# A change to a kernel

A Trainium2 kernel in raw Bass. Each change is traced through the code before it is run; then its result is given, and at the end why.

## The inputs

From the reference program:

~~~python
D_MODEL = 1024
BATCH = 1
SEQ = 512
DEPTH = 2
DEC_BATCH = 8
DEC_SEQ = 8
PAST_LEN = 2048
PAGE_SIZE = 128
N_A_LAYERS = DEPTH // 2
N_B_LAYERS = DEPTH - N_A_LAYERS
A_EXPAND = 128
A_HEADS = D_MODEL // A_EXPAND
A_DK = A_EXPAND
A_DV = D_MODEL // A_HEADS
A_CHUNK = 64
B_HEADS = 16
B_HEAD_DIM = D_MODEL // B_HEADS
Q_BLOCK = 128
D_FF = ((8 * D_MODEL // 3 + 255) // 256) * 256
RMS_EPS = 1e-6
MASK_VALUE = -1e30
MIN_F = 1e-30
kernel_name = 'hgrn2_fox_yoco_step'
F32 = jnp.float32
_drawn_inputs = setup_inputs
def setup_inputs(seed: int = 0) -> dict:
    key = jax.random.key(seed)
    ks = jax.random.split(key, 24)
    n_pages = PAST_LEN // PAGE_SIZE
    n_used = DEC_BATCH * n_pages
    n_pool = (5 * n_used + 3) // 4
    res = (2 * DEPTH) ** -0.5
    sd = D_MODEL ** -0.5
    def nrm(k, shape, s):
        return s * jax.random.normal(k, shape, F32)
    def gain(k, shape):
        return 1.0 + 0.05 * jax.random.normal(k, shape, F32)
    page_table = jax.random.permutation(ks[6], n_pool)[:n_used].reshape(DEC_BATCH, n_pages).astype(jnp.int32)
    return {
        'x_prompt': nrm(ks[0], (BATCH, SEQ, D_MODEL), 1.0),
        'x_sample': nrm(ks[1], (DEC_BATCH, DEC_SEQ, D_MODEL), 1.0),
        'state_hgrn': nrm(ks[2], (N_A_LAYERS, DEC_BATCH, A_HEADS, A_DK, A_DV), 0.5),
        'cache_k': nrm(ks[3], (n_pool, PAGE_SIZE, B_HEADS, B_HEAD_DIM), 1.0),
        'cache_v': nrm(ks[4], (n_pool, PAGE_SIZE, B_HEADS, B_HEAD_DIM), 1.0),
        'cache_logf': jax.nn.log_sigmoid(3.0 + jax.random.normal(ks[5], (n_pool, PAGE_SIZE, B_HEADS), F32)),
        'page_table': page_table,
        'a_norm': gain(ks[7], (N_A_LAYERS, D_MODEL)),
        'a_w_in': nrm(ks[8], (N_A_LAYERS, D_MODEL, 2 * A_HEADS * A_DK + 2 * A_HEADS * A_DV), sd),
        'a_lb': nrm(ks[9], (N_A_LAYERS, A_HEADS * A_DK), 0.5),
        'a_onorm': gain(ks[10], (N_A_LAYERS, A_DV)),
        'a_w_out': nrm(ks[11], (N_A_LAYERS, A_HEADS * A_DV, D_MODEL), sd * res),
        'kv_norm': gain(ks[12], (D_MODEL,)),
        'w_kvf': nrm(ks[13], (D_MODEL, 2 * B_HEADS * B_HEAD_DIM + B_HEADS), sd),
        'b_f': 3.0 + nrm(ks[14], (B_HEADS,), 0.1),
        'k_norm': gain(ks[15], (B_HEAD_DIM,)),
        'b_norm': gain(ks[16], (N_B_LAYERS, D_MODEL)),
        'b_wq': nrm(ks[17], (N_B_LAYERS, D_MODEL, B_HEADS * B_HEAD_DIM), sd),
        'q_norm': gain(ks[18], (N_B_LAYERS, B_HEAD_DIM)),
        'b_wo': nrm(ks[19], (N_B_LAYERS, B_HEADS * B_HEAD_DIM, D_MODEL), sd * res),
        'ffn_norm': gain(ks[20], (DEPTH, D_MODEL)),
        'w_gate_up': nrm(ks[21], (DEPTH, D_MODEL, 2 * D_FF), sd),
        'w_down': nrm(ks[22], (DEPTH, D_FF, D_MODEL), (D_FF ** -0.5) * res),
    }
def setup_inputs(seed=0):
    import zlib
    import numpy as np
    out = dict(_drawn_inputs(seed))
    spreads = {}
    factors = {'cache_logf': 2.934, 'a_onorm': 3.198, 'b_norm': 8.0, 'q_norm': 8.0}
    for name, (base, spread) in spreads.items():
        noise = np.random.default_rng([zlib.crc32(name.encode()), seed]).standard_normal(out[name].shape)
        drawn = base * np.exp(spread * noise) if base else spread * noise
        out[name] = __import__('jax').numpy.asarray(drawn.astype(out[name].dtype))
    for name, factor in factors.items():
        out[name] = (out[name] * factor).astype(out[name].dtype)
    return out
~~~

## The kernel

This version passes the check below. Parts that the changes do not touch are left out, as marked.

~~~python
from contextlib import ExitStack
import numpy as np
import concourse.bass as bass
from concourse import mybir
F32 = mybir.dt.float32
F32R = mybir.dt.float32r
I32 = mybir.dt.int32
ACT = mybir.ActivationFunctionType
ALU = mybir.AluOpType
AX = mybir.AxisListType
P = 128
D = 1024
KD = D // P
SEQ = 512
NB, NQ = 8, 8
# ... lines 16 to 19 left out
BH, DH = 16, 64
FF = 2816
KF = FF // P
PAGES, PAGE = 16, 128
PAST = PAGES * PAGE
# ... lines 25 to 35 left out
def shape_constants():
# ... lines 37 to 39 left out
    c = {
# ... lines 41 to 43 left out
        "c_headmean": (i[:, None] // DH == i[None, :] // DH) / DH,
# ... lines 45 to 52 left out
        "c_rowhead": np.tile(np.repeat(i[:, None] // NQ % 2 == np.arange(2)[None, :], DH, axis=1), (1, 2)),
# ... lines 54 to 62 left out
class Core:
# ... lines 64 to 67 left out
    def page(self, sp, b, p):
        at = b * PAGES + p
# ... lines 70 to 217 left out
def hgrn_layer(k, gain, next_weights):
    nc, ps = k.nc, k.ps
# ... lines 220 to 230 left out
    with ExitStack() as st:
# ... lines 232 to 261 left out
        with nc.Block() as block:
# ... lines 263 to 304 left out
            def _(pe):
# ... lines 306 to 321 left out
                def tile(out, a, b):
                    return pe.matmul(out, a, b, start=True, stop=True, skip_group_check=True)
                def scores(h):
                    kk, qq = keys[:, h % 2], q[:, h % 2]
                    pe.wait_ge(e["decayed"], h + 1)
                    pe.wait_ge(e["evicted"], UNITS * h + V + 1)
                    if h > 0:
                        if turns[h] == 6:
                            pe.wait_ge(e["logged"], h)
                        else:
                            pe.wait_ge(first.raw, 4)
                        pe.wait_ge(e["keyrows"], h)
                        pe.wait_ge(e["squared"], h)
                    for c in range(4):
                        pe.transpose(ps[:, turns[h], c * P:(c + 1) * P], v[:, c * P:(c + 1) * P], k.ident[:])
                        pe.transpose(ps[:, turns[h] + 1, c * P:(c + 1) * P], kd[:, c * P:(c + 1) * P], k.ident[:])
                    pe.transpose(ps[0:NS, 4, 384:512], v[:, SEQ:T], k.ident[:])
                    pe.transpose(ps[0:NS, 3, 384:512], kd[:, SEQ:T], k.ident[:]).then_inc(e["turned"], 1)
                    pe.wait_ge(e["even"], h + 1)
                    if h > 0:
                        pe.wait_ge(e["attended"], h)
                        pe.wait_ge(e["placed"], h)
                    for a in range(4):
                        for l in range(DIAG + 1):
                            for c in range(4):
                                cols = slice(a * P + 32 * c, a * P + 32 * (c + 1))
                                left, right = (kk, qq) if l == DIAG else (x[l], x[l])
                                at = a % 2 * 192 + l * 32
                                tile(ps[rows(c), 2 + a // 2, at:at + 32], left[:, cols], right[:, cols])
                        for c in (0, 2):
                            s = a * P + 32 * c
                            tile(ps[rows(c), 4, a * 96:a * 96 + 32], x[5][:, s:s + 32], x[5][:, s + 32:s + 64])
                        for c in (0, 1):
                            s = a * P + 32 * c
                            tile(ps[rows(c), 4, a * 96 + 32:a * 96 + 96], x[6][:, s:s + 32], x[6][:, a * P + 64:(a + 1) * P])
                    for l in range(SLEVELS + 1):
                        for c in range(2):
                            cols = slice(SEQ + 32 * c, SEQ + 32 * (c + 1))
                            left, right = (kk, qq) if l == SLEVELS else (x[l], x[l])
                            mm = tile(ps[rows(c), 2, 384 + l * 32:384 + (l + 1) * 32], left[:, cols], right[:, cols])
                    mm.then_inc(e["scored"], 1)
# ... lines 363 to 372 left out
                def outputs(h):
# ... lines 374 to 382 left out
                    for b in range(NB):
                        for r in (slice(0, 64), slice(64, P)):
                            mm = pe.matmul(ps[r, 5, b * NQ:(b + 1) * NQ], s0[:, b, r], qd[:, h % 2, SEQ + b * NQ:SEQ + (b + 1) * NQ],
                                           start=False, stop=True, skip_group_check=True)
# ... lines 387 to 404 left out
                for p in range(H):
# ... lines 406 to 409 left out
                    if p >= 1:
                        scores(p - 1)
# ... lines 412 to 420 left out
                scores(H - 1)
# ... lines 422 to 561 left out
            def _(dve):
                STEPS = LEVELS + 1
                def lower_bound():
                    dve.wait_ge(first.late, 16 * len(k.late_loads))
                    dve.tensor_scalar(k.qn8[:], k.qn[:], DH ** -0.5, None, ALU.mult)
# ... lines 567 to 702 left out
class PastDecay:
    TURN, SUM, SPILL, FETCH, STORE, NEW, STORE_NEW, SHIFT = 7, 9, 3, 5, 14, 11, 14, 17
    PAGES_AT = 20
    def __init__(self, k, pages, shift):
        self.k, self.pages, self.shift = k, pages, shift
        self.shifted, self.spilled = (k.sem("pd_" + n) for n in ("shifted", "spilled"))
        self.pages_loaded, self.gather, self.newloaded = (k.sem("pd_" + n) for n in ("pages", "gathered", "newloaded"))
# ... lines 710 to 712 left out
    def load_pages(self, sp):
        k = self.k
        sp.dma_start(self.pages[:], k.w["page_table"].rearrange("b p -> (b p)").unsqueeze(1)).then_inc(self.pages_loaded, 16)
    def fetch(self, pool):
        pool.wait_ge(self.pages_loaded, 16)
        pool.indirect_dma_start(self.gathered, None, self.k.w["cache_logf"].rearrange("n t h -> n (t h)"),
                                bass.IndirectOffsetOnAxis(ap=self.pages[:, 0:1], axis=0)).then_inc(self.gather, 16)
    def room(self, st, x_at):
# ... lines 721 to 725 left out
        self.off, self.lnew = k.sb(st, "pd_off", [P, PAGES + 1]), k.sb(st, "pd_lnew", [P, NQ])
# ... lines 727 to 747 left out
    def load_shift(self, sp):
        sp.wait_ge(self.newstored, 32)
        for c in range(4):
            for a in range(2):
                at = a * DH + c * 2 * NQ
# ... lines 753 to 822 left out
    def pool_new(self, pool):
# ... lines 824 to 834 left out
        pool.wait_ge(self.offset, PAGES + 1)
        pool.tensor_scalar(self.cnew[:, 0, :], tile[:, at], self.off[:, PAGES:PAGES + 1], None, ALU.subtract).then_inc(self.cum, 1)
# ... lines 837 to 843 left out
class Pages:
# ... lines 845 to 847 left out
    def __init__(self, k):
# ... lines 849 to 853 left out
        while len(self.order) < 2 * NB * PAGES:
            if n < NB * PAGES:
                self.order += [("k", n), ("k", n + 1)] if n % 2 == 0 else []
            self.order += [("v", m) for m in self.mixed_at(n)]
            n += 1
        self.index = {page: l for l, page in enumerate(self.order)}
    def mixed_at(self, n):
        last, lag = NB * PAGES, self.LAG
        if n < last:
            return [n - lag] if n >= lag else []
        return [m for m in (last - lag + 2 * (n - last), last - lag + 2 * (n - last) + 1) if m < last]
    def add(self, homes):
        self.homes += homes
    def home(self, which, m):
        return self.homes[self.index[which, m] % self.HOMES]
    def done(self, which, m):
        l = self.index[which, m]
        return self.loaded[l % self.HOMES], (l // self.HOMES + 1) * 16
    def load(self, sp, l, number=None):
        which, m = self.order[l]
        if number is None:
            number = self.number(sp, l)
        sp.dma_start(self.homes[l % self.HOMES], self.caches[which][bass.ds(number, 1)].rearrange("o t n -> t (o n)")
                     ).then_inc(self.loaded[l % self.HOMES], 16)
    def number(self, sp, l):
        _, m = self.order[l]
        return self.k.page(sp, m // PAGES, m % PAGES)
def attention(k, kf, qf, vrows, oT, past, pages, row_stored, room):
    nc, ps = k.nc, k.ps
    e = {n: k.sem("at_" + n) for n in (
        "const", "fixed", "selected", "filled", "scored", "saved", "mx", "max", "exp", "sum", "inv", "queries", "tailed",
        "vnew", "mixed", "om", "rload", "newrows", "selloaded", "headed")}
    u = {n: k.sem("pa_" + n) for n in (
        "const", "rounded", "ones", "qhigh", "khigh", "qlow", "klow", "rows", "scored", "max", "exp", "inv", "scaled", "mixed", "done")}
    copied = {n: k.sem("at_copied_" + n) for n in ("act", "dve")}
    nextw = {n: k.sem("at_next_" + n) for n in ("loaded", "high", "low")}
    G, C, J = 4, 4, KD
    KSTEPS, LAST = NB * PAGES, NB * PAGES + 11
    RING, KSLOTS = 3, 4
    MIX_BANK, UNIT_BANK, OUT_BANK = 5, 6, 7
# ... lines 894 to 900 stand in the diff
        return PAGES * (c + 1) + (5 if c < NB - 1 else 2) + half
    mixed_last = {m // PAGES: n for n in range(LAST) for m in pages.mixed_at(n) if m % PAGES == PAGES - 1}
    def out_step(c):
        return mixed_last[c] + 1
    def unit_at(n, lag):
        j, i = divmod(n - lag - FIRST_UNIT, PAIR_STEPS)
        return U * j + i if 0 <= j < KD and i < U else None
    def mix_at(n):
        w = unit_at(n, MIX_LAG)
        return w // 2 if w is not None and w % 2 == 0 else None
    ring, ordinal = {}, {"act": {}, "dve": {}}
    def enter(entry, engine):
        ring[entry] = len(ring)
        ordinal[engine][ring[entry]] = len(ordinal[engine])
    for n in range(LAST + 2):
        if n < KSTEPS:
            enter(("key", n, 0), "act")
            enter(("key", n, 1), "dve")
# ... lines 919 to 926 stand in the diff
                    enter(("prob", c, 2 * half), "act")
                    enter(("prob", c, 2 * half + 1), "dve")
            if n == prob_step(c, 1):
                enter(("new", c), "dve")
# ... lines 931 to 936 stand in the diff
    def ring_bank(n):
        return ps[:, 2 + n % RING, :]
    def tile(c):
        return slice(TILE * c, TILE * (c + 1))
    at = [k.pages_at]
    def put(name, shape, dt=F32):
        size = 4
        for d in shape[1:]:
            size *= d
        first, at[0] = at[0], at[0] + (size + 31) // 32 * 32
        return nc.alloc_sbuf_tensor_at("at_" + name, shape, dt, offset=first)
    qa, ka = (put(n, [P, 2, SEQ], F32R) for n in ("qa", "ka"))
    qb, kb = (put(n, [DH + 4, 2, SEQ], F32R) for n in ("qb", "kb"))
    upr, upt = put("upr", [P, PR, SEQ]), put("upt", [P, PT, SEQ])
    assert at[0] >= k.pages_at + 4 * (2 * KF * P + D)
    causal_r, ident_r = put("causal_r", [P, P], F32R), put("ident_r", [P, P], F32R)
    unm, utot, uinv = (put(n, [P, U]) for n in ("unm", "utot", "uinv"))
    causal = upr[:, 0, 0:P]
    kt, pr, pp = put("kt", [P, KSLOTS, SEQ]), put("pr", [P, 2, PAST]), put("pp", [P, PAGES, P])
    qp = put("qp", [P, 2, J, TILE])
    rowr, sel, rowsel = put("rowr", [P, 2, SEQ], F32R), put("sel", [P, G, P]), put("rowsel", [P, G, P], F32R)
    rowl, rown = put("rowl", [2 * BH, P], F32R), put("rown", [2 * BH, NB, NQ], F32R)
    scausal, pickq, rowhead = put("scausal", [P, NQ]), put("pickq", [P, 2 * C * NQ]), put("rowhead", [P, VW])
    mx, tot, nm, total, inv = (put(n, [P, w]) for n, w in (("mx", G + 1), ("tot", 3), ("nm", 1), ("total", 1), ("inv", 2)))
    stail, ptail, om = put("stail", [P, NQ]), put("ptail", [P, NQ]), put("om", [P, VW])
    far = put("pages", [P, 2, D])
    assert at[0] <= nc.sbuf_top, (at[0], nc.sbuf_top)
    vn, ptt, headrow = room[0:NQ, 0:D], room[0:NQ, D:D + P], room[0:2 * BH, D + P:D + 2 * P]
    pages.add([far[:, 0, :], far[:, 1, :], vrows[:, 4, :]])
    assert len(pages.homes) == pages.HOMES
    sample = lambda flat: flat.rearrange("p (j n) -> p j n", j=KD)[:, :, SEQ:T]
    ks, qs = sample(kf), sample(qf)
    def packed(b, r):
        t = qp[DH * r:DH * (r + 1), b % 2]
        return bass.AP(t.tensor, t.offset + r * NQ, [list(t.ap[0]), [C * TILE + 2 * NQ, 2], [TILE, C], [1, NQ]])
    def query(b, r):
        return qs[DH * r:DH * (r + 1), :, b * NQ:(b + 1) * NQ].rearrange("p (a j) n -> p a j n", a=2)
    def pairs(rows, c):
# ... lines 975 to 979 left out
    with nc.Block() as block:
        @block.sync
        def _(sp):
            AHEAD = pages.HOMES // 2 + 2
            def page(l):
                number = pages.number(sp, l)
                if l >= pages.HOMES:
                    which, m = pages.order[l - pages.HOMES]
# ... lines 988 to 991 left out
                elif l == pages.HOMES - 1:
                    sp.wait_ge(row_stored, 128)
                pages.load(sp, l, number)
            def row(b):
                if b >= 2:
                    sp.wait_ge(e["scored"], PAGES * (b - 1))
                sp.dma_start(rowr[:, b % 2, :].bitcast(F32), k.neg_decay[b * BH:(b + 1) * BH].rearrange("h s (g n) -> (h s g) n", g=4)
                             ).then_inc(e["rload"], 16)
            def new_values(c):
                if c >= 1:
                    sp.wait_ge(e["mixed"], c * PAGES)
                sp.dma_start(vn, k.out["v_sample"][c].rearrange("q h d -> q (h d)")).then_inc(e["vnew"], 16)
            def unit_rows(j):
# ... lines 1005 to 1008 left out
                sp.dma_start(qb[DH + 2:DH + 4].bitcast(F32), k.cum_prompt[0:2, 2 * j:2 * j + 2]).then_inc(u["rows"], 16)
                sp.dma_start(kb[DH:DH + 2].bitcast(F32), k.cum_prompt[2:4, 2 * j:2 * j + 2]).then_inc(u["rows"], 16)
# ... lines 1011 to 1013 left out
            for l in range(pages.EARLY, pages.EARLY + 2):
# ... lines 1015 to 1017 left out
            for l in range(pages.EARLY + 2, pages.EARLY + 6):
# ... lines 1019 to 1025 left out
            for l in range(pages.EARLY + 6, pages.HOMES):
# ... lines 1027 to 1030 left out
            l = pages.HOMES
            for n in range(LAST + AHEAD):
                if n % PAGES == AHEAD + 1 and 2 <= n // PAGES + 1 < NB:
                    row(n // PAGES + 1)
# ... lines 1035 to 1039 left out
                while l < len(pages.order) and (l < pages.index["k", n // 2 * 2] if n < KSTEPS else True):
                    page(l)
                    l += 1
                    if n >= KSTEPS and pages.order[l - 1][1] % 2 == 1:
# ... lines 1044 to 1046 left out
        def _(pe):
# ... lines 1048 to 1050 left out
            def key(n, f):
                q, a = divmod(n, 2)
                if a == 0 and f == 0:
                    for p in range(2):
                        pe.wait_ge(*pages.done("k", 2 * q + p))
                x = ring["key", n, f]
                reuse(x)
                for i in range(2):
                    j = C * a + 2 * f + i
                    for p in range(2):
                        mm = pe.transpose(ring_bank(x)[:, (2 * i + p) * P:(2 * i + p + 1) * P],
                                          pages.home("k", 2 * q + p)[:, j * P:(j + 1) * P], k.ident[:])
                mm.then_inc(e["filled"], 1)
            def scores(n):
                b, group, a, half = n // PAGES, n // 4, n % 2, n // 2 % 2
                if n % 4 == 0 and group >= 2:
                    pe.wait_ge(e["saved"], group - 1)
                if n % PAGES == 0:
                    pe.wait_ge(e["queries"], 2 * b + 2)
                wait_copied(pe, ring["key", n, 0])
                wait_copied(pe, ring["key", n, 1])
                for c in range(C):
                    mm = pe.matmul(ps[tile(c), group % 2, half * 2 * P:(half + 1) * 2 * P], qp[:, b % 2, C * a + c, :],
                                   kt[:, (2 * n + c // 2) % KSLOTS, c % 2 * 2 * P:(c % 2 + 1) * 2 * P],
                                   start=n % 4 == 0, stop=False, skip_group_check=True)
                if n % 4 == 3:
                    if n % PAGES == 3:
                        pe.wait_ge(e["rload"], 16 * b + 16)
                        pe.wait_ge(e["selected"], 1)
                    mm = pe.matmul(ps[:, group % 2, :], rowsel[:, group % G, :], rowr[:, b % 2, :], start=False, stop=True,
                                   skip_group_check=True)
                mm.then_inc(e["scored"], 1)
            def tail(b):
                n = ring["tail", b]
                bank = ring_bank(n)
                reuse(n)
                if b == 0:
                    pe.wait_ge(e["const"], 48)
                    pe.wait_ge(e["newrows"], 32)
                    pe.wait_ge(e["fixed"], 2)
                pe.matmul(bank[:, 0:NQ], rowl[:], rown[:, b, :], start=True, stop=False, skip_group_check=True)
                pe.matmul(bank[:, 0:NQ], k.ident[:], scausal[:], start=False, stop=False, skip_group_check=True)
                for a in range(2):
                    for c in range(C):
                        mm = pe.matmul(bank[tile(c), 0:NQ], qp[:, b % 2, C * a + c, :], ks[:, C * a + c, b * NQ:(b + 1) * NQ],
                                       start=False, stop=a == 1, skip_group_check=True)
                mm.then_inc(e["filled"], 1)
# ... lines 1098 to 1108 left out
            def mix(m):
                c, p = divmod(m, PAGES)
                pe.wait_ge(*pages.done("v", m))
                if p == 0 and c > 0:
                    pe.wait_ge(e["om"], c)
                if p % 4 == 0:
                    wait_copied(pe, ring["prob", c, p // 4])
                rows = pages.home("v", m)
                for t in range(C):
                    out = ps[tile(t), MIX_BANK, 0:VW].rearrange("p (a n) -> p a n", a=2)
                    mm = pe.matmul(out, pp[:, p, tile(t)], pairs(rows, t), start=p == 0, stop=False, skip_group_check=True)
                if p == PAGES - 1:
                    wait_copied(pe, ring["new", c])
                    pe.wait_ge(e["vnew"], (c + 1) * 16)
                    for t in range(C):
                        out = ps[tile(t), MIX_BANK, 0:VW].rearrange("p (a n) -> p a n", a=2)
                        mm = pe.matmul(out, ptt[:, tile(t)], pairs(vn, t), start=False, stop=True, skip_group_check=True)
                mm.then_inc(e["mixed"], 1)
            def pick(c):
                n = ring["pick", c]
                pe.wait_ge(e["om"], c + 1)
                reuse(n)
                for a in range(2):
                    mm = pe.matmul(ring_bank(n)[:, a * C * NQ:(a + 1) * C * NQ], om[:, a * P:(a + 1) * P],
                                   pickq[:, a * C * NQ:(a + 1) * C * NQ], start=True, stop=True)
                mm.then_inc(e["filled"], 1)
            def unit_score(w):
                j, a, i = unit(w)
                n = width(w)
                if w == 0:
                    pe.wait_ge(u["rounded"], 2)
                if w % U == 0:
                    pe.wait_ge(u["rows"], 32 * j + 32)
                    pe.wait_ge(u["qhigh"], 4 * j + 4)
                    pe.wait_ge(u["khigh"], 4 * j + 4)
                    pe.wait_ge(u["qlow"], 2 * j + 2)
                    pe.wait_ge(u["klow"], 2 * j + 2)
                if w > 0:
                    pe.wait_ge(u["exp"], w)
                out = ps[:, UNIT_BANK, 0:n]
                pe.matmul(out, qa[:, a, i * P:(i + 1) * P], ka[:, a, 0:n], start=True, stop=False)
                pe.matmul(ps[:, UNIT_BANK, i * P:n], ident_r[:], causal_r[:], start=False, stop=False)
                pe.matmul(out, qb[:, a, i * P:(i + 1) * P], kb[:, a, 0:n], start=False, stop=True).then_inc(u["scored"], 1)
            def unit_turn(w):
                n = ring["unit", w]
                pe.wait_ge(u["scaled"], w + 1)
                reuse(n)
                for c in range(width(w) // P):
                    mm = pe.transpose(ring_bank(n)[:, c * P:(c + 1) * P], upr[:, w % PR, c * P:(c + 1) * P], k.ident[:])
                mm.then_inc(e["filled"], 1)
            def unit_mix(t):
                j, _, i = unit(2 * t)
                if i == 0 and j > 0:
                    pe.wait_ge(u["done"], j)
# ... lines 1163 to 1185 stand in the diff
                            probabilities(c, 2 * half)
# ... lines 1187 to 1199 stand in the diff
                x = ring["key", n, 0]
                act.wait_ge(e["filled"], x + 1)
                if n >= 2:
                    act.wait_ge(e["scored"], n - 1)
                act.activation(kt[:, 2 * n % KSLOTS, :], ring_bank(x), ACT.Copy).then_inc(copied["act"], 1)
            def save(group):
                b, g = divmod(group, G)
                act.wait_ge(e["scored"], 4 * group + 4)
                if b >= 2:
                    act.wait_ge(e["filled"], ring["prob", b - 2, g] + 1)
                act.activation(pr[:, b % 2, g * SEQ:(g + 1) * SEQ], ps[:, group % 2, :], ACT.Identity, bias=past.shift[:, b:b + 1]
                               ).then_inc(e["saved"], 1)
            def exponentials(c, half):
                if half == 0:
                    act.wait_ge(e["max"], c + 1)
                    if c > 0:
                        act.wait_ge(e["sum"], c)
                        act.wait_ge(e["filled"], ring["new", c - 1] + 1)
                    act.activation(ptail[:], stail[:], ACT.Exp, bias=nm[:, 0:1], accum_out=tot[:, 2:3]).then_inc(e["exp"], 1)
                rows = pr[:, c % 2, half * D:(half + 1) * D]
                act.activation(rows, rows, ACT.Exp, bias=nm[:, 0:1], accum_out=tot[:, half:half + 1]).then_inc(e["exp"], 1)
            def probability(c, g):
                n = ring["prob", c, g]
                act.wait_ge(e["filled"], n + 1)
                if c > 0:
                    act.wait_ge(e["mixed"], (c - 1) * PAGES + 4 * g + 4)
                act.activation(pp[:, 4 * g:4 * g + 4, :], ring_bank(n).rearrange("p (a n) -> p a n", a=4), ACT.Copy
                               ).then_inc(copied["act"], 1)
            def query_high(j):
                if j == 0:
                    act.wait_ge(row_stored, 128)
                else:
                    act.wait_ge(u["scored"], U * j)
                for a in range(2):
                    own = slice(DH * a, DH * (a + 1))
                    for out in (qa[own, a, :], qb[0:DH, a, :]):
                        act.activation(out, qf[own, j * T:j * T + SEQ], ACT.Copy).then_inc(u["qhigh"], 1)
            def unit_exponential(w):
                n = width(w)
                act.wait_ge(u["max"], w + 1)
                if w >= PR:
                    act.wait_ge(e["filled"], ring["unit", w - PR] + 1)
                if w >= U:
                    act.wait_ge(u["inv"], w - U + 1)
                act.activation(upr[:, w % PR, 0:n], ps[:, UNIT_BANK, 0:n], ACT.Exp, bias=unm[:, w % U:w % U + 1],
                               accum_out=utot[:, w % U:w % U + 1]).then_inc(u["exp"], 1)
            def unit_copy(w):
                n, x = width(w), ring["unit", w]
                act.wait_ge(e["filled"], x + 1)
                if w >= PT:
                    act.wait_ge(u["mixed"], (w - PT) // 2 + 1)
                act.activation(upt[:, 0, 0:n], ring_bank(x)[:, 0:n], ACT.Copy).then_inc(copied["act"], 1)
            def output(j):
                act.wait_ge(u["mixed"], 4 * j + 4)
                act.activation(oT[:, j * T:j * T + SEQ], ps[:, OUT_BANK, :], ACT.Copy).then_inc(u["done"], 1)
            act.wait_ge(past.shifted, 128)
            for n in range(LAST + 2):
                if n < KSTEPS:
                    key(n)
                if n == 0:
                    act.wait_ge(e["selloaded"], 16)
                    act.activation(rowsel[:], sel[:], ACT.Copy).then_inc(e["selected"], 1)
# ... lines 1262 to 1269 stand in the diff
                            exponentials(c, half)
                w = unit_at(n, 1)
                if w is not None:
                    unit_exponential(w)
                w = unit_at(n, TURN_LAG)
                if w is not None and w % 2 == 0:
                    unit_copy(w)
                for c in range(NB):
                    for half in range(2):
                        if n == prob_step(c, half):
                            probability(c, 2 * half)
                j, i = divmod(n - FIRST_UNIT, PAIR_STEPS)
                if i == OUT_LAG and 0 <= j < KD:
                    output(j)
                if n == FIRST_UNIT - 8:
                    query_high(0)
                    act.wait_ge(u["const"], 16)
                    act.activation(causal_r[:], causal, ACT.Copy).then_inc(u["rounded"], 1)
# ... lines 1288 to 1293 stand in the diff
        @block.gpsimd
        def _(pool):
            raw, high, low = (r[:, 0:KD, :] for r in k.ring)
            pool.wait_ge(row_stored, 128)
            for rows in (qb, kb):
                pool.memset(rows[DH:DH + 4].bitcast(F32), 1.0).then_inc(u["ones"], 1)
            for j in range(KD):
                if j > 0:
                    pool.wait_ge(u["scored"], U * j)
                for a in range(2):
                    own, other = slice(DH * a, DH * (a + 1)), slice(DH * (1 - a), DH * (2 - a))
                    for rows in (own, other):
                        pool.tensor_copy(ka[rows, a, :], kf[own, j * T:j * T + SEQ]).then_inc(u["khigh"], 1)
                for a in range(2):
                    own, other = slice(DH * a, DH * (a + 1)), slice(DH * (1 - a), DH * (2 - a))
                    pool.wait_ge(u["khigh"], 4 * j + 2 * a + 2)
                    pool.tensor_tensor(kb[0:DH, a, :], kf[own, j * T:j * T + SEQ], ka[own, a, :].bitcast(F32), ALU.subtract
                                       ).then_inc(u["klow"], 1)
                    pool.wait_ge(u["qhigh"], 4 * j + 2 * a + 1)
                    pool.tensor_tensor(qa[other, a, :], qf[own, j * T:j * T + SEQ], qa[own, a, :].bitcast(F32), ALU.subtract
                                       ).then_inc(u["qlow"], 1)
            pool.wait_ge(nextw["high"], 1)
            pool.wait_ge(u["mixed"], 4 * KD)
            pool.tensor_tensor(low, raw, high.bitcast(F32), ALU.subtract).then_inc(nextw["low"], 1)
        @block.vector
        def _(dve):
            def key(n):
                x = ring["key", n, 1]
                dve.wait_ge(e["filled"], x + 1)
                if n >= 2:
                    dve.wait_ge(e["scored"], n - 1)
                dve.tensor_copy(kt[:, (2 * n + 1) % KSLOTS, :], ring_bank(x)).then_inc(copied["dve"], 1)
            def group_max(group):
                b, g = divmod(group, G)
                dve.wait_ge(e["saved"], group + 1)
                dve.tensor_reduce(mx[:, g:g + 1], pr[:, b % 2, g * SEQ:(g + 1) * SEQ], AX.X, ALU.max).then_inc(e["mx"], 1)
            def maximum(c):
                dve.wait_ge(e["mx"], G * c + G)
                dve.wait_ge(e["tailed"], 2 * c + 2)
# ... lines 1333 to 1335 left out
            def tail(b):
                n = ring["tail", b]
                dve.wait_ge(e["filled"], n + 1)
                if b > 0:
                    dve.wait_ge(e["exp"], 3 * b)
                dve.tensor_scalar(stail[:], ring_bank(n)[:, 0:NQ], past.shift[:, b:b + 1], None, ALU.add).then_inc(e["tailed"], 1)
                dve.wait_ge(e["tailed"], 2 * b + 1)
                dve.tensor_reduce(mx[:, G:G + 1], stail[:], AX.X, ALU.max).then_inc(e["tailed"], 1)
                dve.wait_ge(e["tailed"], 2 * b + 2)
                dve.sem_inc(copied["dve"], 1)
            def queries(b):
                if b >= 2:
                    dve.wait_ge(e["scored"], PAGES * (b - 1))
                for r in range(2):
                    dve.tensor_copy(packed(b, r), query(b, r)).then_inc(e["queries"], 1)
            def probability(c, g):
                n = ring["prob", c, g]
                dve.wait_ge(e["filled"], n + 1)
                if c > 0:
                    dve.wait_ge(e["mixed"], (c - 1) * PAGES + 4 * g + 4)
                dve.tensor_copy(pp[:, 4 * g:4 * g + 4, :], ring_bank(n).rearrange("p (a n) -> p a n", a=4)
                                ).then_inc(copied["dve"], 1)
            def new_probabilities(c):
                n = ring["new", c]
                dve.wait_ge(e["filled"], n + 1)
                if c > 0:
                    dve.wait_ge(e["mixed"], c * PAGES)
# ... lines 1363 to 1370 left out
            def outputs(c):
                dve.wait_ge(e["inv"], c + 1)
                dve.wait_ge(e["mixed"], (c + 1) * PAGES)
# ... lines 1374 to 1382 left out
                n, s = width(w), slice(w % U, w % U + 1)
                dve.wait_ge(u["scored"], w + 1)
                if w >= U:
                    dve.wait_ge(u["exp"], w - U + 1)
                dve.tensor_reduce(unm[:, s], ps[:, UNIT_BANK, 0:n], AX.X, ALU.max, negate=True).then_inc(u["max"], 1)
            def unit_scale(w):
                n, s = width(w), slice(w % U, w % U + 1)
                dve.wait_ge(u["exp"], w + 1)
                if w >= U:
                    dve.wait_ge(u["scaled"], w - U + 1)
                dve.reciprocal(uinv[:, s], utot[:, s]).then_inc(u["inv"], 1)
                dve.wait_ge(u["inv"], w + 1)
                dve.tensor_scalar(upr[:, w % PR, 0:n], upr[:, w % PR, 0:n], uinv[:, s], None, ALU.mult).then_inc(u["scaled"], 1)
            def unit_copy(w):
                n, x = width(w), ring["unit", w]
                dve.wait_ge(e["filled"], x + 1)
                if w >= PT:
                    dve.wait_ge(u["mixed"], (w - PT) // 2 + 1)
                dve.tensor_copy(upt[:, 1, 0:n], ring_bank(x)[:, 0:n]).then_inc(copied["dve"], 1)
            dve.memset(qp[:], 0.0).then_inc(e["fixed"], 1)
            dve.wait_ge(e["fixed"], 1)
            queries(0)
            dve.wait_ge(past.shifted, 128)
            for n in range(LAST + 2):
                w = unit_at(n, 1)
                if w is not None:
                    unit_max(w)
                for c in range(NB):
                    if n == out_step(c):
                        outputs(c)
                if n < KSTEPS:
                    key(n)
                if n % 4 == 1 and 5 <= n <= KSTEPS + 1:
                    group_max(n // 4 - 1)
                    if n % PAGES == 1:
                        maximum(n // PAGES - 1)
                if w is not None:
                    unit_scale(w)
# ... lines 1421 to 1428 stand in the diff
                            probability(c, 2 * half + 1)
                    if n == prob_step(c, 1):
                        new_probabilities(c)
                        sums(c)
# ... lines 1433 to 1438 stand in the diff
                    queries(n // PAGES + 1)
class Split:
    def __init__(self, k, oT, high, low):
        self.k, self.o, self.high, self.low = k, oT[:].rearrange("p (k n) -> p k n", n=T), high, low
        self.rounded, self.rest = k.sem("sr_high"), k.sem("sr_low")
    def scalar(self, act):
        for f in range(KD):
            act.activation(self.high[:, f, :], self.o[:, f, :], ACT.Copy).then_inc(self.rounded, 1)
    def vector(self, dve):
        for f in range(KD):
            dve.wait_ge(self.rounded, f + 1)
            dve.tensor_tensor(self.low[:, f, :], self.o[:, f, :], self.high[:, f, :].bitcast(F32), ALU.subtract).then_inc(self.rest, 1)
def trunk(k, name, gains, layer, w_first, split=None, heads=None, ready=0, begun=0, small=None, spilled=False):
    nc, ps, gain = k.nc, k.ps, gains[f"ffn{layer}"]
    e = {n: k.sem(f"{name}_{n}") for n in (
        "weighed", "high", "low", "used", "freed", "streamed", "squared", "added", "summed", "logged", "rstd", "xhigh", "xlow",
        "gated", "silu", "scaled", "mixed", "product", "fhigh", "flow")}
    loaded = [k.sem(f"{name}_loaded{s}") for s in range(2)]
    restored = [k.sem(f"{name}_restored{f}") for f in range(KD)] if spilled else []
    CHUNKS = 2
    UNITS = [("o", f) for f in range(KD)] + [(g, i) for i in range(KF) for g in "gu"] + [
        ("d" if c < CHUNKS - 1 else "D", f) for f in range(KD) for c in range(CHUNKS)]
    TAIL = len(UNITS)
    if heads:
        UNITS += [("f", 0)] + [(g, j) for g in "qkv" for j in range(KD)]
    N = len(UNITS)
    at = {u: n for n, u in enumerate(UNITS)}
    outputs = [n for n in range(N) if UNITS[n][0] != "d"]
    place = {n: m for m, n in enumerate(outputs)}
    KW = KF // CHUNKS
    sources = {"o": (w_first, 0), "g": (k.w["w_gate_up"][layer], 0), "u": (k.w["w_gate_up"][layer], FF),
               "d": (k.w["w_down"][layer], 0), "D": (k.w["w_down"][layer], 0),
               "f": (k.w["w_kvf"], 2 * D), "q": (k.w["b_wq"][0], 0), "k": (k.w["w_kvf"], 0), "v": (k.w["w_kvf"], D)}
    sh, sl = k.fh[:, 0:KD, :], k.fh[:, KD:2 * KD, :]
    def kind(n):
        return UNITS[n][0] if 0 <= n < N else ""
    def width(n):
        return BH if kind(n) == "f" else P
# ... lines 1477 to 1486 left out
    with ExitStack() as st:
        sb = lambda n, shape, dt=F32: k.sb(st, f"{name}_{n}", shape, dt)
        wraw, wh, wl = k.ring
        if small is None:
# ... lines 1491 to 1766 left out
class AttentionInputs:
    def __init__(self, k, row_stored, past, pages):
        self.k, self.row_stored, self.past, self.pages = k, row_stored, past, pages
        fh, fl = k.fh_plain, k.fl_plain
        self.kf, self.qf = fh[:, 0:KD * T], fh[:, KD * T:2 * KD * T]
        self.vrows, self.krows = (fl[:, i * 5 * D:(i + 1) * 5 * D].rearrange("p (c n) -> p c n", c=5) for i in range(2))
# ... lines 1773 to 1801 left out
    def past_transfers(self, sp, n, xlow, squared):
# ... lines 1803 to 1813 left out
        if n == past.PAGES_AT:
            sp.wait_ge(past.stored, 32)
            for l in range(Pages.EARLY):
                self.pages.load(sp, l)
# ... lines 1818 to 1836 left out
    def row_stores(self, sp, used, units):
# ... lines 1838 to 1845 left out
        store("v", self.vrows, 0, e["valrows"])
        store("k", self.krows, 0, e["keyrows"])
        sp.wait_ge(used, units)
        store("v", self.vrows, 1, e["valrows"])
# ... lines 1850 to 1863 left out
        k, e, ps = self.k, self.e, self.k.ps
# ... lines 1865 to 1922 left out
    def scalar(self, act, n):
        k, e, ps, sq, c4 = self.k, self.e, self.k.ps, self.sq, self.c4
# ... lines 1925 to 1964 left out
        if self.value(n - 1):
            j = self.units[n - 1][1]
            act.wait_ge(e["valturned"], j + 1)
            act.activation(self.vrows[:, 0:4, j * P:(j + 1) * P], ps[:, 6, :].rearrange("p (c n) -> p c n", c=4), ACT.Copy)
            act.activation(self.vrows[0:NS, 4, j * P:(j + 1) * P], ps[0:NS, 7, 0:P], ACT.Copy).then_inc(e["valrows"], 1)
# ... lines 1970 to 1988 left out
        k, e, ps, c4 = self.k, self.e, self.k.ps, self.c4
# ... lines 1990 to 2029 left out
OUTS = [("y_prompt", (1, SEQ, D)), ("y_sample", (NB, NQ, D)), ("hgrn_prompt", (1, 1, H, P, P)),
        ("k_prompt", (1, SEQ, BH, DH)), ("v_prompt", (1, SEQ, BH, DH)), ("logf_prompt", (1, SEQ, BH)),
        ("hgrn_sample", (1, NB, H, P, P)), ("k_sample", (NB, NQ, BH, DH)), ("v_sample", (NB, NQ, BH, DH)),
        ("logf_sample", (NB, NQ, BH))]
def program(nc, a, outs):
    with ExitStack() as stack:
# ... lines 2036 to 2039 left out
        k.ps = stack.enter_context(nc.psum_tensor("ps", [P, 8, 512], F32))
# ... lines 2041 to 2056 left out
        k.table = sb("table", [1, NB * PAGES], I32)
# ... lines 2058 to 2061 left out
        for half in range(2):
            k.late_loads += [(k.qn[half * DH:(half + 1) * DH, :], a["q_norm"][0].rearrange("(p o) -> p o", o=1)),
                             (k.kn[half * DH:(half + 1) * DH, :], a["k_norm"].rearrange("(p o) -> p o", o=1))]
# ... lines 2065 to 2068 left out
        with ExitStack() as wide:
            k.fh, k.fh_plain = k.both(wide, "f_h", [P, KF, T])
            with ExitStack() as ring:
# ... lines 2072 to 2080 left out
                pages = Pages(k)
                pages.add(blocks(k.xT[:].rearrange("p k n -> p (k n)"), 4) + blocks(k.fh_plain[:, 2 * KD * T:], 3) + blocks(spare, 3))
                heads = AttentionInputs(k, row_stored, past, pages)
# ... lines 2084 to 2086 left out
            attention(k, heads.kf, heads.qf, heads.vrows, oT, past, pages, row_stored, spare[:, 3 * D:])
# ... lines 2088 to 2111 left out
~~~

## The check

Each version is built for the chip and then run in the instruction-level simulator with its race detector on. The run must end, and the outputs must be finite and agree with the reference within bounds. A version can fail by a data race, a semaphore race, a deadlock, NaN or inf, wrong values, a read of memory that it has not written, or a refusal by the build. The simulator fills memory that was never written with NaN and refuses most reads of bytes that still belong to an earlier tile.

## Change 1, to the kernel above

~~~diff
--- before.py
+++ after.py
@@ -894,7 +894,7 @@
     TILE, VW = 2 * 2 * NQ, 2 * P
     U, PR, PT = 8, 3, 2
     FIRST_UNIT, PAIR_STEPS = 20, 15
-    TURN_LAG, MIX_LAG, OUT_LAG = 2, 4, 11
+    TURN_LAG, MIX_LAG, OUT_LAG = 2, 3, 10
     def exp_step(c, half):
         return PAGES * (c + 1) + (2 + half if c < NB - 1 else 1)
     def prob_step(c, half):
@@ -919,8 +919,6 @@
         w = unit_at(n, TURN_LAG)
         if w is not None:
             enter(("unit", w), "act" if w % 2 == 0 else "dve")
-        if n < KSTEPS and n % PAGES == 12:
-            enter(("tail", n // PAGES), "dve")
         for c in range(NB):
             for half in range(2):
                 if n == prob_step(c, half):
@@ -931,6 +929,8 @@
         for c in range(NB):
             if n == out_step(c):
                 enter(("pick", c), "dve")
+        if n < KSTEPS and n % PAGES == 12:
+            enter(("tail", n // PAGES), "dve")
     def wait_copied(eng, n):
         name = "act" if n in ordinal["act"] else "dve"
         eng.wait_ge(copied[name], ordinal[name][n] + 1)
@@ -1163,23 +1163,16 @@
                 for a in range(2):
                     wait_copied(pe, ring["unit", 2 * t + a])
                 for c in range(i + 1):
-                    for a in range(2):
-                        mm = pe.matmul(ps[DH * a:DH * (a + 1), OUT_BANK, i * P:(i + 1) * P],
-                                       vrows[:, c, (2 * j + a) * DH:(2 * j + a + 1) * DH], upt[:, a, c * P:(c + 1) * P],
-                                       start=c == 0, stop=c == i, skip_group_check=True)
+                    for q in range(4):
+                        mm = pe.matmul(ps[tile(q), OUT_BANK, i * P:(i + 1) * P], vrows[:, c, 2 * j * DH + TILE * q:2 * j * DH + TILE * (q + 1)],
+                                       upt[:, q // 2, c * P:(c + 1) * P], start=c == 0, stop=c == i, skip_group_check=True)
                 mm.then_inc(u["mixed"], 1)
             for n in range(LAST + 2):
                 if n < KSTEPS:
                     key(n, 0)
                     key(n, 1)
-                if 1 <= n <= KSTEPS:
-                    scores(n - 1)
-                if mix_at(n) is not None:
-                    unit_mix(mix_at(n))
                 if unit_at(n, TURN_LAG) is not None:
                     unit_turn(unit_at(n, TURN_LAG))
-                if n < KSTEPS and n % PAGES == 12:
-                    tail(n // PAGES)
                 for c in range(NB):
                     for half in range(2):
                         if n == prob_step(c, half):
@@ -1187,13 +1180,19 @@
                             probabilities(c, 2 * half + 1)
                     if n == prob_step(c, 1):
                         new_probabilities(c)
-                for m in pages.mixed_at(n):
-                    mix(m)
                 for c in range(NB):
                     if n == out_step(c):
                         pick(c)
                 if unit_at(n, 0) is not None:
                     unit_score(unit_at(n, 0))
+                if n < KSTEPS and n % PAGES == 12:
+                    tail(n // PAGES)
+                if 1 <= n <= KSTEPS:
+                    scores(n - 1)
+                for m in pages.mixed_at(n):
+                    mix(m)
+                if mix_at(n) is not None:
+                    unit_mix(mix_at(n))
         @block.scalar
         def _(act):
             def key(n):
@@ -1262,8 +1261,6 @@
                 if n == 2:
                     act.wait_ge(e["headed"], 16)
                     act.activation(rowl[:], headrow, ACT.Copy).then_inc(e["fixed"], 1)
-                if n % 4 == 0 and 4 <= n <= KSTEPS:
-                    save(n // 4 - 1)
                 for c in range(NB):
                     for half in range(2):
                         if n == exp_step(c, half):
@@ -1288,6 +1285,8 @@
                     act.activation(ident_r[:], k.ident[:], ACT.Copy).then_inc(u["rounded"], 1)
                 if i == U + 1 and 0 <= j < KD - 1:
                     query_high(j + 1)
+                if n % 4 == 0 and 4 <= n <= KSTEPS:
+                    save(n // 4 - 1)
             act.wait_ge(nextw["loaded"], 16)
             act.wait_ge(u["scored"], U * KD)
             act.activation(k.ring[1][:, 0:KD, :], k.ring[0][:, 0:KD, :], ACT.Copy).then_inc(nextw["high"], 1)
@@ -1421,8 +1420,6 @@
                 w = unit_at(n, TURN_LAG)
                 if w is not None and w % 2 == 1:
                     unit_copy(w)
-                if n < KSTEPS and n % PAGES == 12:
-                    tail(n // PAGES)
                 for c in range(NB):
                     for half in range(2):
                         if n == prob_step(c, half):
@@ -1433,6 +1430,8 @@
                 for c in range(NB):
                     if n == out_step(c):
                         finish(c)
+                if n < KSTEPS and n % PAGES == 12:
+                    tail(n // PAGES)
                 if n == 0:
                     queries(1)
                 if n % PAGES == 4 and 2 <= n // PAGES + 1 < NB:
~~~

### Trace

1. The hunks in order:
 - `MIX_LAG` 4→3 and `OUT_LAG` 11→10.
 - Ring table: `tail` is entered last in a step (PSUM banks 2 to 4, `filled`, `copied`).
 - `unit_mix`: two 64-partition matmuls become four 32-partition ones into bank 7. The PE step loses its early `scores`, `unit_mix` and `tail`.
 - PE step: `tail`, `scores`, `mix`, `unit_mix` now come last, in that order.
 - ACT: `save` moves to the end of the step (`saved`, `pr`, banks 0/1).
 - DVE: `tail` moves behind `finish`.

2. Does ring numbering still match all three queues? The table gives key0, key1, unit, prob/new, pick, tail. PE fills in the order `key`, `unit_turn`, `probabilities`, `new_probabilities`, `pick`, (`unit_score`), `tail`. DVE copies key, `unit_copy`, `probability`, `new_probabilities`, `finish`, `tail`. ACT copies key, `unit_copy`, `probability`. At n=12 the order is keys then tail on PE and DVE; at n=28, where a unit falls (n-20=8, lag 2 gives i=6), it is keys, unit, tail on PE. All agree, so `filled` and `copied` counts keep their meaning.

3. Does `MIX_LAG` 3 find both copies? Pair 0: units 0 and 1 are scored at 20 and 21, turned at 22 and 23, and t=0 is mixed at 23. At 23 `unit_turn(1)` stands before `unit_mix(0)` on PE, and DVE copies unit 1 in its own step 23. `wait_copied(pe, ring["unit", 2 * t + a])` is therefore reachable. Reuse of `upt`: unit 2 is copied at 24 and waits `mixed` 1, made at 23; unit 3 waits (3-2)//2+1 = 1. No circle.

4. Output: the last mix of a pair is i=6, at offset 9. `output(j)` runs at offset 10 and waits `4 * j + 4`. The next pair's first mix is at offset 18 and waits `u["done"]`. Bank 7 is ordered in both directions. Last pair: starts at 125, mixes end at 134, output at 135, inside `range(LAST + 2)`, which ends at 140.

5. Operands of the new matmul: q=0..3 writes partitions 0, 32, 64, 96, from 32 columns of `vrows` at 2j·64+32q. For q=2 that is head 2j+1, and `q // 2` picks `upt` 1; it matches the old rows 64..127. K=128, N=128, same dtypes. `mix` already uses 32-partition outputs at `tile(t)`. Does `start=c == 0` in one quadrant hurt another? The Trainium skill's PSUM page says a first matmul clears the written bits over the bank in the quadrants written only, so the four chains are independent. Earlier column ranges i are already complete, and only bits are cleared, not data. Values agree.

6. Does `scores` behind `unit_score` close a cycle? `unit_score(w)` at step n waits `exp` w, from ACT step n `unit_exponential(w-1)`, which needs DVE `unit_max(w-1)`, first in DVE step n, which needs the score made at PE step n-1. Before it, ACT `key(n)` waits `scored` n-1, made by `scores(n-2)` in PE step n-1. `save(n // 4 - 1)` waits `scored` n, made by `scores(n-1)` behind `unit_score`. With `save` left ahead of `unit_exponential` this would be a cycle; the diff puts it at the end, so the cycle does not close. `group_max` at n+1 needs that save. End: save(31) at 128, `maximum(7)` at 129, exponentials(7) at 129. `scores(4g)` waits `saved` g-1, for group g-2, saved at ACT step 4g-4: earlier.

7. Pick and mix meet at n=38: `outputs(0)` on DVE waits `mixed` 16. The printed uses fit a lag of 22 (11 double steps end at 138), so page 15 is mixed at 37. Then `pick(0)` waits `om` 1, and `mix` of page 16 waits `om` 1. `new_probabilities(1)` waits `mixed` 16, already there. At 131 the same holds, with page 111 at 130.

8. Tail: PE `tail(b)` precedes `scores(16b+11)`, and `queries(b+2)` waits for all 16 scores of b, so `qp` stays ordered; the TensorE page has matmuls finish in program order. DVE tail waits `exp` 3b, made at step 16b+3, and `maximum(b)` waits `2 * c + 2` at 16b+17. `stail` and `mx` remain ordered.

9. SP: `row(6)` waits `scored` 80, made at PE step 80, now behind `unit_score(32)`, which waits `rows` 160. The issue point of `unit_rows(4)` is in lines left out. SP runs `AHEAD` iterations in front, which makes an earlier issue plausible, not proven. Likewise `tail(0)` now precedes `scores(11)` and waits `newrows`, issued in lines left out.

10. No printed fault remains. The riskiest access is `unit_mix` reading `upt[:, 1]` in the step that turns unit 2t+1; `wait_copied(pe, ring["unit", 2 * t + a])` closes it. The forecast is a pass, with a small remainder for an SP cycle in omitted lines.

Verdict before the run: it passes the check (chance of passing: 88 in 100).

### Result

The version passed the check. It also gave the right result on a Trainium2 chip.

## Why change 1 passed

A near version deadlocked:

~~~text
DeadlockException: Deadlock detected!
simulate(): machine quiescent with 43 timeline(s) still parked — deadlock:
  core 0 I-16564: parked on SemWait { wait: SyncWait { sync_type: semaphore, id: 213, ant_name: Some("pa_exp"), wait_mode: sem_ge_imm, wait_value: Some(4), wait_reg: None }, receive_overhead_ns: 29 }
  core 0 I-20462: parked on SemWait { wait: SyncWait { sync_type: semaphore, id: 187, ant_name: Some("at_scored"), wait_mode: sem_ge_imm, wait_value: Some(24), wait_reg: None }, receive_overhead_ns: 8 }
[cut]
~~~

From that version to this one:

~~~diff
--- before.py
+++ after.py
@@ -895,5 +895,5 @@
     U, PR, PT = 8, 3, 2
     FIRST_UNIT, PAIR_STEPS = 20, 15
-    TURN_LAG, MIX_LAG, OUT_LAG = 2, 4, 11
+    TURN_LAG, MIX_LAG, OUT_LAG = 2, 3, 10
     def exp_step(c, half):
         return PAGES * (c + 1) + (2 + half if c < NB - 1 else 1)
@@ -1188,10 +1188,10 @@
                 if n < KSTEPS and n % PAGES == 12:
                     tail(n // PAGES)
+                if 1 <= n <= KSTEPS:
+                    scores(n - 1)
                 for m in pages.mixed_at(n):
                     mix(m)
                 if mix_at(n) is not None:
                     unit_mix(mix_at(n))
-                if 1 <= n <= KSTEPS:
-                    scores(n - 1)
         @block.scalar
         def _(act):
@@ -1262,6 +1262,4 @@
                     act.wait_ge(e["headed"], 16)
                     act.activation(rowl[:], headrow, ACT.Copy).then_inc(e["fixed"], 1)
-                if n % 4 == 0 and 4 <= n <= KSTEPS:
-                    save(n // 4 - 1)
                 for c in range(NB):
                     for half in range(2):
@@ -1288,4 +1286,6 @@
                 if i == U + 1 and 0 <= j < KD - 1:
                     query_high(j + 1)
+                if n % 4 == 0 and 4 <= n <= KSTEPS:
+                    save(n // 4 - 1)
             act.wait_ge(nextw["loaded"], 16)
             act.wait_ge(u["scored"], U * KD)
~~~

The riskiest move is `scores(n - 1)`, which now stands behind `unit_score` in the PE step. `unit_score(w)` waits `pe.wait_ge(u["exp"], w)`, and that count comes from `unit_exponential(w-1)` in the same ACT step. `save` waits `4 * group + 4` of `scored`, whose last count `scores(n - 1)` makes in that same step n. So `save` has to follow `unit_exponential` on ACT, and the diff puts it last in the step.

The near version kept `save` ahead of `unit_exponential`. At n=24, `save(5)` waits `scored` 24, which `scores(23)` makes behind `unit_score(4)`. That matmul waits `exp` 4, which `unit_exponential(3)` makes behind `save(5)`. The two printed waits, `pa_exp` 4 and `at_scored` 24, are these. I-16564 is likely the PE instruction and I-20462 the ACT one. At n=20 `unit_score(0)` has no `exp` wait, so 24 is the first step where the circle closes.

The rule comes from the code: each queue waits in program order. The other edits between the two versions do not break the circle, since `scores` follows `unit_score` in both and neither lag enters it. The kernel before the change could keep `save` early because its `scores` stood ahead of `unit_score`.

The trace in hindsight. The forecast was right, and by the real cause. Step 6 decided it: it names the circle that an early `save` would make and the move that removes it, which the near version's message bears out. Recounted: `mixed` 1 at step 23, the last output at 135, `save(31)` at 128, and `rows` 160 for `unit_score(32)` at step 80 all hold. Step 10 calls the `upt` read the riskiest access, while the near version broke at the place step 6 covers. Step 7 inferred a lag of 22, and step 9 rested on left-out SP lines. The pass settles step 9's doubt that an SP circle might lie there; it does not confirm the value 22.

To carry over. When matmuls are moved behind others on one queue, trace each consumer's wait for the same step, and check that no engine waits on the moved work before it makes the count that the work ahead of it needs.
